# A change to a kernel

A Trainium2 kernel in raw Bass. Each change is traced through the code before it is run; then its result is given, and at the end why.

## The inputs

From the reference program:

~~~python
D_MODEL = 1024
BATCH = 1
SEQ = 256
DEPTH = 2
N_META = 16
N_MIXERS = 2
N_A_LAYERS = (DEPTH + 1) // 2
N_B_LAYERS = DEPTH // 2
DA_HEADS = 8
DA_HEAD_DIM = D_MODEL // (2 * DA_HEADS)
DA_V_DIM = 2 * DA_HEAD_DIM
Q_BLOCK = 128
SUBLN_EPS = 1e-5
RW_HEAD_DIM = 64
RW_HEADS = D_MODEL // RW_HEAD_DIM
RW_DECAY_LORA = 64
RW_AAA_LORA = 64
RW_GATE_LORA = 160
RW_N_MIX = 6
RW_LNX_EPS = 64e-5
D_FF = 2816
N_EXPERTS = 8
TOP_K = 2
D_FF_EXPERT = 3584
LN_EPS = 1e-5
DEEPNORM_ALPHA = (2.0 * DEPTH) ** 0.25
DEEPNORM_BETA = (8.0 * DEPTH) ** -0.25
N_EVEN = (DEPTH + 1) // 2
N_ODD = DEPTH // 2
MLA_HEADS = 8
MLA_Q_RANK = 384
MLA_KV_RANK = 256
MLA_NOPE = 64
MLA_ROPE = 32
MLA_V = 64
MLA_QK = MLA_NOPE + MLA_ROPE
RET_HEADS = 8
RET_DK = 64
RET_DV = 64
RET_CHUNK = 128
RET_DECAY_BASE = 5.0
GLA_HEADS = 4
GLA_DK = 128
GLA_DV = 256
GLA_GATE_RANK = 16
GLA_TAU = 16.0
GLA_CHUNK = 64
CONV_W = 3
ROPE_THETA = 10000.0
EPS = 1e-6
EVEN_OUT = MLA_HEADS * MLA_V + RET_HEADS * RET_DV
def setup_inputs(seed=0):
    out = dict(first_inputs(seed))
    for name, value in second_inputs(seed + 1).items():
        if name != "x":
            out[name + "_2"] = value
    return out
def setup_inputs(seed=0):
    import zlib
    import numpy as np
    out = dict(_drawn_inputs(seed))
    spreads = {}
    factors = {'attn_lam_k2': 5.596,
     'attn_subln_g': 2.674,
     'rw_k_k': 3.286,
     'rw_lnx_g': 3.473,
     'rw_lnx_b': 3.015,
     'mla_q_norm_2': 8.0,
     'mla_kv_norm_2': 8.0,
     'mla_q_head_norm_2': 8.0,
     'mla_k_head_norm_2': 8.0,
     'ret_out_norm_2': 18.808,
     'mix_norm_odd_2': 2.926,
     'gla_b_gate_fwd_2': 3.871,
     'gla_b_gate_bwd_2': 3.927,
     'gla_out_norm_2': 19.209,
     'ffn_conv_b_2': 13.97,
     'ffn_norm_2': 8.0}
    for name, (base, spread) in spreads.items():
        noise = np.random.default_rng([zlib.crc32(name.encode()), seed]).standard_normal(out[name].shape)
        drawn = base * np.exp(spread * noise) if base else spread * noise
        out[name] = __import__('jax').numpy.asarray(drawn.astype(out[name].dtype))
    for name, factor in factors.items():
        out[name] = (out[name] * factor).astype(out[name].dtype)
    return out
~~~

## The kernel

This version passes the check below. Parts that the changes do not touch are left out, as marked.

~~~python
import numpy as np
import concourse.bass as bass
from concourse import mybir
from contextlib import ExitStack, nullcontext
D, T0, T1, C = 1024, 272, 256, 56
FF, FE, NE = 2816, 3584, 8
ALPHA = float(4.0 ** 0.25)
LAM_INIT = 0.8 - 0.6 * float(np.exp(0.0))
BW = 3072
RING = 3
SLOTS = 2
PIECE = 1024
# ... lines 13 to 30 left out
        t += tiles_of("ffn_gu", g("ffn_w_gate", 0), 8, [(128 * f, 128)])
        t += tiles_of("ffn_gu", g("ffn_w_up", 0), 8, [(128 * f, 128)])
# ... lines 33 to 38 left out
    t += tiles_of("rw_o", g("rw_w_o", 0), 8, cuts(D, 128))
    t += tiles_of("router", g("moe_w_router", 0), 8, [(0, 8)])
# ... lines 41 to 45 left out
    t += tiles_of("e_c", w, 8, cuts(640, 128))
# ... lines 47 to 65 left out
    t += tiles_of("o_o", g("w_out_odd_2", 0), 8, cuts(D, 128))
# ... lines 67 to 136 left out
    for name, n, _ in items:
# ... lines 138 to 199 left out
        c.append((n, T0, lambda _, a=a: np.broadcast_to(a[None], (128, T0))))
# ... lines 201 to 227 left out
        key = key if isinstance(key, tuple) else (key,)
# ... lines 229 to 232 left out
    def wait_ge(self, *events):
        for sem, v in events:
            if v > self.past.get(id(sem), 0):
                self.eng.wait_ge(sem, v)
                self.past[id(sem)] = v
    def way(self):
        return Lane(self.eng, self.past)
class Counting:
    def step(self, *args, **kw):
        return self
    wait_ge = then_inc = matmul = transpose = tensor_tensor = tensor_scalar = scalar_tensor_tensor = step
# ... lines 244 to 257 left out
    def take(self, key, n=1):
        b = self.turn
        if b % n or b + n > 8:
            b = -(-b // n) * n % 8
        self.turn = (b + n) % 8
        free = [ev for k in self.held[b:b + n] if k is not None for ev in self.gone.get(k, ())]
        self.held[b:b + n] = [key] * n
        self.at[key] = b
        return b, free
    def __getitem__(self, key):
        key = key if isinstance(key, tuple) else (key,)
# ... lines 269 to 271 left out
    high, low, slot, before = {}, {}, {}, {}
# ... lines 273 to 321 left out
def build(nc, x_d, ws_d, par_d, con_d, dis_d, scn_d, rel_d, ow_d, moe_d, pos_d, out_d):
# ... lines 323 to 326 left out
    with ctx:
# ... lines 328 to 332 left out
        cc, nc_ = columns(consts())
        ring = sb("ring", [128, RING, BW])
        par_t, con_t, pos_t = sb("par", [128, np_]), sb("con", [128, nc_]), sb("pos", [128, 8], i32)
        flag_t = sb("flag", [128, 8], i32)[:, 0:1]
        xt = sb("xt", [128, 8 * T0])
        AB = 8 * T0
# ... lines 339 to 348 left out
        for key, n in (("ffn", 22 * T0), ("moe", 3 * T1), ("conv0", 22 * T1), ("conv1", 22 * T1)):
# ... lines 350 to 358 left out
        ps_t = ctx.enter_context(nc.psum_tensor("ps", [128, 8, 512], fp32))
        PS = ps_t[:, :, :]
        def par(n):
            return par_t[:, pc[n][0]:pc[n][0] + pc[n][1]]
        def con(n):
            return con_t[:, cc[n][0]:cc[n][0] + cc[n][1]]
# ... lines 365 to 380 left out
        s_in = {n: sem(f"s_in_{n}") for n in ("x", "par", "con", "pos", "dis", "scn", "rel", "ow", "moe")}
        IN_X, IN_PAR, IN_CON, IN_POS, IN_DIS, IN_SCN, IN_REL, IN_OW, IN_MOE = (
# ... lines 383 to 388 left out
        psum = Banks()
# ... lines 390 to 395 left out
        for n, (t, _, _) in enumerate(flat):
# ... lines 397 to 427 left out
        class Parts:
            def __init__(self, name, s, n, T, step, off=0):
                self.name, self.step, self.T, self.off = name, step, T, off
                self.hf, self.lf = xh[s], xl[s]
                self.h, self.l = (v[s][:, off:off + n * T].rearrange("p (n t) -> p n t", n=n) for v in (xh, xl))
            def ready(self, k):
                return dv["low", self.name, k - k % self.step]
# ... lines 435 to 443 left out
            e.matmul(out, ah, bl, start=False, stop=False)
            return e.matmul(out, al, bh, start=False, stop=stop)
# ... lines 446 to 465 stand in the diff
                wh, wl, ready = tile_parts(i)
                nk, cw = flat[i][0][2], flat[i][0][4]
                for j, (t0, tn) in enumerate(spans):
                    b, free = psum.take((name, n, j))
                    w.wait_ge(*free, *ready, *begin)
                    for k in range(nk):
                        c = slice(x.off + k * x.T + t0, x.off + k * x.T + t0 + 128)
                        if n + j == 0:
                            w.wait_ge(x.ready(k))
# ... lines 475 to 480 left out
        def colsum_pe(w, e, key, mat, src, n, T, *begin):
            b, free = psum.take(key)
            w.wait_ge(*free, IN_CON, *begin)
# ... lines 484 to 490 stand in the diff
            for n, i in enumerate(tiles[name]):
                if n == 7:
                    b, free = psum.take((key, "mean"))
# ... lines 494 to 503 stand in the diff
            for k in range(8):
                w.wait_ge(ac[key, "square", k])
                last = e.matmul(PS[:, b, 0:T], con("o1024"), tmp[:, k, :], start=k == 0, stop=k == 7)
            last.then_inc(*pe.on(key, "var"))
        def layer_norm_dve(w, e, key, src, dst, small, T, x, then=None):
# ... lines 509 to 524 left out
        def layer_norm_act(w, e, key, src, dst, tmp, small, g, bb, x, *free, then=None):
# ... lines 526 to 528 left out
            w.wait_ge(pe[key, "var"], IN_CON, IN_PAR)
            e.activation(small, PS[:, psum[key, "var"], 0:small.shape[1]], ACT.Sqrt, bias=con("eps")[:, 0:1]).then_inc(*ac.on(key, "root"))
# ... lines 531 to 539 left out
        def rms_norm_pe(w, e, key, tmp, n, T, mat):
            b, free = psum.take((key, "var"))
            w.wait_ge(*free, IN_CON)
            for k in range(n):
                w.wait_ge(ac[key, "square", k])
                last = e.matmul(PS[:, b, 0:T], con(mat), tmp[:, k, :], start=k == 0, stop=k == n - 1)
            last.then_inc(*pe.on(key, "var"))
        def rms_norm_act(w, e, key, src, dst, tmp, small, n, x, begin, free):
            for k in range(n):
                w.wait_ge(*begin)
# ... lines 550 to 557 left out
        def rms_norm_dve(w, e, key, src, dst, small, n, T, g, x, begin):
            b = psum[key, "var"]
            w.wait_ge(pe[key, "var"], dv.now(), *begin)
# ... lines 561 to 570 left out
                    low_part(w, e, x, a, dst[:, a:k + 1, :])
        def staged(n, stages):
            for step in range(n + stages - 1):
# ... lines 574 to 579 stand in the diff
        Qa, Ka, Oa = (at(i * AB, 8, T0) for i in range(3))
        VT = at(3 * AB, 3, 1024)
        o = 3 * AB + 3072
# ... lines 583 to 605 left out
        x_attn, x_ao, x_ffn = Parts("attn", 0, 8, T0, 2), Parts("attn out", 1, 8, T0, 1), Parts("ffn in", 0, 8, T0, 2)
        def attention_pe(w, e):
            w.wait_ge(dv["cleared"])
            linear_pe(w, e, "attn_qk", x_attn, T0)
# ... lines 610 to 641 left out
            def sums(i, hs):
                b, free = psum.take(("sub", i))
                w.wait_ge(*free, dv["sub row"])
                for h in hs:
                    w.wait_ge(ac["sub squares", h])
                    last = e.matmul(PS[0:8, b, 0:T0], a_row[:, 7 - h:15 - h], Qa[:, h, :], start=h == hs[0], stop=h == hs[-1])
                last.then_inc(*pe.on("sub", i))
            scores(0)
            for u in range(NUN + 3):
# ... lines 651 to 653 left out
                    values((u - 6) // 2)
                if 1 < u < NUN + 2:
                    rest(u - 2)
# ... lines 657 to 662 stand in the diff
                e.matmul(PS[:, b, 0:T0], bc(con("ident")[0:8, h:h + 1], 128), a_small[0:8, :], start=True, stop=True).then_inc(*pe.on("sub scale", h))
            residual_pe(w, e, "attn_o", x_ao, T0, "ln00", Ka)
            layer_norm_pe(w, e, "ln00", Oa, T0)
            pe.mark("attention")
        def attention_dve(w, e):
# ... lines 668 to 674 left out
            e.memset(a_row[:, 7:8], 1.0 / 128).then_inc(*dv.on("sub row"))
# ... lines 676 to 722 left out
            w.wait_ge(pe["sub", 0])
            e.tensor_scalar(a_small[0:8, :], PS[0:8, psum["sub", 0], 0:T0], 1e-5, None, ADD).then_inc(*dv.on())
            psum.gone["sub", 0] = [dv.now()]
            w.wait_ge(pe["sub", 1], dv.now())
            e.tensor_tensor(a_small[0:8, :], a_small[0:8, :], PS[0:8, psum["sub", 1], 0:T0], ADD).then_inc(*dv.on("sub eps"))
            psum.gone["sub", 1] = [dv.now()]
            w.wait_ge(ac["sub root"])
            e.reciprocal(a_small[0:8, :], a_small[0:8, :]).then_inc(*dv.on("sub scales"))
            for h in range(9):
                if h < 8:
                    w.wait_ge(pe["sub scale", h], dv.now())
                    e.scalar_tensor_tensor(out=Oa[:, h, :], in0=Oa[:, h, :], scalar=lam[:, 6:7], in1=PS[:, psum["sub scale", h], 0:T0], op0=MUL, op1=MUL).then_inc(
# ... lines 735 to 746 left out
        def attention_act(w, e):
# ... lines 748 to 757 left out
            w.wait_ge(IN_CON, IN_DIS)
            for h in range(8):
                e.activation(slope[:, h, :], con("ident"), ACT.Copy, scale=-2.0 ** (-1 - h)).then_inc(*ac.on())
# ... lines 761 to 788 left out
            def values(h):
                w.wait_ge(pe["values", h])
                e.activation(Oa[:, h, :], PS[:, psum["values", h], 0:T0], ACT.Copy).then_inc(*ac.on("values", h))
                e.activation(Qa[:, h, :], PS[:, psum["values", h], 0:T0], ACT.Square).then_inc(*ac.on("sub squares", h))
# ... lines 793 to 800 left out
            w.wait_ge(dv["sub eps"])
            e.activation(a_small[0:8, :], a_small[0:8, :], ACT.Sqrt).then_inc(*ac.on("sub root"))
            for h in range(8):
                w.wait_ge(dv["sub scaled", h], pe["scores", NUN - 1])
# ... lines 805 to 807 left out
            layer_norm_act(w, e, "ln00", Ka, X, Oa, a_small, "ln_g00", "ln_b00", x_ffn, pe["after", "attn_v"])
# ... lines 809 to 815 left out
        class Hidden:
# ... lines 817 to 819 left out
            def ready(self, k):
                return self.lows["hidden", self.name, k]
        def hidden_pool(w, e, H, f, src, ready):
            w.wait_ge(ready, ac["hidden", H.name, f])
            e.tensor_tensor(H.l[:, f, :], src, f32(H.h[:, f, :]), SUB).then_inc(*po.on("hidden", H.name, f))
        fa = arena_of["ffn"]
        f_R, f_tmp, f_small = cut(fa, 0, 8, T0), cut(fa, AB, 8, T0), cut(fa, 2 * AB, T0)
# ... lines 827 to 833 stand in the diff
        def ffn_act(w, e):
            w.wait_ge(*bar("attention"))
            for n, i in enumerate(tiles["ffn_gu"]):
                f, s = n // 2, f_sg[n // 2 % 2]
                split_high(w, e, i)
                if n % 2 == 0:
                    w.wait_ge(pe["ffn_gu", n], *([po["hidden", "ffn", f - 2]] if f > 1 else []))
                    e.activation(s[:, 0, :], PS[:, psum["ffn_gu", n], 0:T0], ACT.Sigmoid).then_inc(*ac.on("ffn sigmoid", f))
# ... lines 842 to 846 left out
            layer_norm_act(w, e, "ln01", f_R, X, f_tmp, f_small, "ln_g01", "ln_b01", None, then=first_mix_act)
            ac.mark("ffn")
        def ffn_dve(w, e):
# ... lines 850 to 853 left out
            for n, i in enumerate(tiles["ffn_gu"]):
                f, s, b = n // 2, f_sg[n // 2 % 2], psum["ffn_gu", n]
# ... lines 856 to 859 left out
                else:
                    w.wait_ge(pe["ffn_gu", n], dv.now())
                    e.tensor_tensor(s[:, 1, :], s[:, 1, :], PS[:, b, 0:T0], MUL).then_inc(*dv.on("ffn product", f))
                psum.gone["ffn_gu", n] = [dv.now()]
# ... lines 864 to 871 left out
        def ffn_pool(w, e):
            w.wait_ge(*bar("attention"))
            for f in range(len(tiles["ffn_gu"]) // 2):
                hidden_pool(w, e, H_ffn, f, f_sg[f % 2][:, 1, :], dv["ffn product", f])
            po.mark("ffn")
        Rr, Kr, KK, Vr, Yb = (at(i * AB, 8, T0) for i in range(5))
# ... lines 878 to 884 left out
        x_mix = [Parts(f"mix{m}", m % 2, 8, T0, 1) for m in range(3)]
        mix_free = ("ffn_gu", "attn_o", "rkv0")
# ... lines 887 to 892 left out
        def lora_pe(w, e, m, name):
            xs = XF[m % 2]
            for n, i in enumerate(tiles[name]):
                b, free = psum.take((name, n))
                wv, cw, ready = raw_tile(i)
                w.wait_ge(*free, ready)
# ... lines 899 to 901 left out
                pe.mark(name, n)
                block_ends(i)
# ... lines 904 to 911 stand in the diff
                    bs, free = psum.take(("kk sum",))
                    w.wait_ge(*free, IN_CON)
                w.wait_ge(ac["kk square", n])
                last = e.matmul(PS[0:16, bs, 0:T0], con("heads64")[:, 14 - 2 * n:30 - 2 * n], XS[:, n % 2, :], start=n == 0, stop=n == 7)
# ... lines 916 to 919 left out
            for k in range(8):
                b, free = psum.take(("kk", k))
                w.wait_ge(*free, dv["kk scales"])
                for p in range(2):
                    last = e.matmul(PS[64 * p:64 * p + 64, b, 0:T0], bc(con("ident")[0:16, 2 * k + p:2 * k + p + 1], 64), ns16[0:16, :], start=True, stop=True)
# ... lines 925 to 955 left out
        def first_mix_act(w, e, n):
            if n < 8:
                w.wait_ge(ac["ln01", "out", n], dv["own share"], *([dv["low", "mix0", n - 4]] if n > 3 else []))
# ... lines 959 to 961 left out
        def project_dve(w, e):
# ... lines 963 to 969 left out
            def step(m, k):
# ... lines 971 to 990 left out
            e.reciprocal(ns16[0:16, :], ns16[0:16, :]).then_inc(*dv.on("kk scales"))
# ... lines 992 to 996 left out
        def project_act(w, e):
            first_mix_act(w, e, 8)
            w.wait_ge(*bar("ffn"))
            for m, dst in enumerate((Rr, Kr, Vr)):
                for n, i in enumerate(tiles[f"rkv{m}"]):
# ... lines 1002 to 1007 left out
                    w.wait_ge(pe[f"rkv{m}", n])
                    e.activation(dst[:, n, :], PS[:, psum[f"rkv{m}", n], 0:T0], ACT.Copy).then_inc(*ac.on(f"rkv{m}", n))
# ... lines 1010 to 1107 left out
        def scan_pe(w, e):
            w.wait_ge(ac["project"], IN_SCN)
            def steps(n):
                d = dirs[n]
                for hf in range(2):
                    for name, src in (("w2", HW), ("a2", HA)):
                        for i in range(4):
                            b, free = psum.take((name, n, hf, i))
                            w.wait_ge(*free)
                            c = 128 * (4 * hf + i)
                            e.matmul(PS[:, b, 0:T0], sn(name)[64 * n:64 * n + 64, c:c + 128], src[64 * n:64 * n + 64, :], start=True, stop=True).then_inc(
# ... lines 1119 to 1124 stand in the diff
                    c0, cn = CH[c]
                    cs = slice(c0, c0 + cn)
                    for q in range(2):
# ... lines 1128 to 1136 left out
                        if q == 0:
                            b, free = psum.take(("Vt", *u), 2)
                            w.wait_ge(*free)
                            for i, p in HEADS:
                                last = e.matmul(PS[turned(i, p, cn), bank(b, i), col(i)], Vr[own(p), i, cs], con("ident")[own(p), own(p)], start=True, stop=True)
# ... lines 1142 to 1258 left out
        def scan_act(w, e):
            w.wait_ge(IN_SCN, IN_PAR)
            def steps(n):
# ... lines 1262 to 1285 left out
                def identity(ci):
                    if ci < NC:
                        w.wait_ge(*([pe["N", n, ci - 1]] if ci else [dv["prepared", n, 1]]))
# ... lines 1289 to 1328 left out
            def bonus():
                for k in range(8):
                    for n, v in ((0, VV[:, k, :]), (1, va1)):
                        w.wait_ge(pe["out a", n, k], dv["prepared", 1, 1], *([dv["out b", k - 1]] if n and k else []))
# ... lines 1333 to 1350 left out
        def scan_dve(w, e):
# ... lines 1352 to 1355 left out
            def steps(n):
                d = dirs[n]
                for hf in range(2):
# ... lines 1359 to 1362 left out
                    for i in range(4):
# ... lines 1364 to 1367 left out
                        e.tensor_tensor_scan(cum, sn(f"begin{n}"), ld, 0.0, MUL, ADD).then_inc(*dv.on())
# ... lines 1369 to 1391 left out
                    e.scalar_tensor_tensor(out=A, in0=kk, scalar=-1.0, in1=t1, op0=MUL, op1=MUL).then_inc(*dv.on("prepared", n, hf))
# ... lines 1393 to 1437 left out
                            e.tensor_tensor(d.S, d.S, decay, MUL).then_inc(*dv.on("S", *u))
                        else:
                            e.tensor_tensor(pairs(d.S), eights(b), pairs(decay), MUL).then_inc(*dv.on("S", *u))
# ... lines 1441 to 1454 left out
            def bonus():
                for k in range(8):
# ... lines 1457 to 1466 left out
                    e.scalar_tensor_tensor(out=va, in0=va, scalar=par("r_k")[:, k:k + 1], in1=Rr[:, k, :], op0=MUL, op1=MUL).then_inc(*dv.on("quad", k))
# ... lines 1468 to 1485 left out
        x_ro = Parts("rwkv out", 0, 8, T0, 1)
        def out_pe(w, e):
            w.wait_ge(*bar("scan"))
            for k in range(8):
                b, free = psum.take(("centred", k))
                w.wait_ge(*free, IN_CON)
                e.matmul(PS[:, b, 0:T0], con("centre"), Yb[:, k, :], start=True, stop=True).then_inc(*pe.on("centred", k))
            b, free = psum.take(("y var",))
            w.wait_ge(*free)
            for k in range(8):
# ... lines 1496 to 1506 stand in the diff
            w.wait_ge(*bar("scan"))
            for k in range(8):
# ... lines 1509 to 1511 left out
            w.wait_ge(pe["y var"], IN_CON)
            e.activation(rs[0:16, :], PS[0:16, psum["y var",], 0:T0], ACT.Sqrt, bias=con("eps")[0:16, 2:3]).then_inc(*ac.on("y root"))
            for k in range(8):
                w.wait_ge(dv["gated", k])
                high_part(e, x_ro, k, Yb[:, k:k + 1, :])
            for i in tiles["rw_o"]:
                split_high(w, e, i)
            layer_norm_act(w, e, "ln10", Rr, X, Kr, at(2 * AB, T0), "ln_g10", "ln_b10", None)
            ac.mark("out")
        def out_dve(w, e):
# ... lines 1522 to 1529 left out
            e.reciprocal(rs[0:16, :], rs[0:16, :]).then_inc(*dv.on("y scales"))
# ... lines 1531 to 1541 left out
            for n, i in enumerate(tiles["rw_o"]):
                split_low(w, e, i)
                w.wait_ge(pe["rw_o", n])
                e.scalar_tensor_tensor(out=Rr[:, n, :], in0=X[:, n, :], scalar=ALPHA, in1=PS[:, psum["rw_o", n], 0:T0], op0=MUL, op1=ADD).then_inc(
# ... lines 1546 to 1549 left out
        def out_pool(w, e):
            w.wait_ge(*bar("scan"))
            w.wait_ge(IN_CON)
            e.tensor_copy(heads_out[0:16], bc(con("ident")[0:16, 0:16, None], 16, 64)).then_inc(*po.on("heads out"))
            po.mark("out")
        T = T1
        XA = 8 * T
# ... lines 1557 to 1563 left out
        def take(*shape):
            nonlocal moe_o
            v = cut(moe_ar, moe_o, *shape)
            moe_o += int(np.prod(shape))
            return v
        m_con = take(nm)
        iota, before, ones = (m_con[:, mc[n][0]:mc[n][0] + 128] for n in ("iota", "lt", "ones"))
# ... lines 1571 to 1589 left out
        i_router = tiles["router"][0]
# ... lines 1591 to 1606 left out
        def gathered(e):
            return [v[e % 2][:, 0:1024].rearrange("p (k t) -> p k t", k=8) for v in (xh, xl)]
        def routed(e):
            return [v[e % 2][:, 0:1024].rearrange("p (a b) -> p a b", a=2) for v in (xh, xl)]
        def router_pe(w, e):
            _, bi, x0 = flat[i_router]
            wv = ring[:, bi % RING, x0:x0 + 64].rearrange("p (k c) -> p k c", k=8)
            banks = []
            for j in range(2):
# ... lines 1616 to 1623 stand in the diff
                        last.then_inc(*pe.on("logits", j))
            for j in range(2):
                b, free = psum.take(("by token", j), 2)
                w.wait_ge(*free)
# ... lines 1628 to 1633 stand in the diff
            e.matmul(PS[:, b, 8:16], ones, s8[:, 0, :], start=True, stop=False)
# ... lines 1635 to 1643 stand in the diff
                for j in range(2):
                    for v in (xh, xl):
                        last = e.matmul(PS[:, b + d // 4, 128 * (d % 4):128 * (d % 4) + 128], by_token(v, j)[:, 128 * d:128 * d + 128],
# ... lines 1647 to 1651 left out
        def router_dve(w, e):
# ... lines 1653 to 1665 left out
            w.wait_ge(ac["router exp"])
# ... lines 1667 to 1672 left out
            for j in range(2):
# ... lines 1674 to 1677 left out
                w.wait_ge(dv.now(), IN_CON)
                e.tensor_tensor(g2[:, j], g2[:, j], con("before").rearrange("p (e j) -> p e j", e=8), MUL).then_inc(*dv.on())
# ... lines 1680 to 1694 left out
            w.wait_ge(pe["places"])
            e.tensor_copy(m_pos, PS[:, psum["places"], 0:24]).then_inc(*dv.on())
# ... lines 1697 to 1711 left out
            w.wait_ge(ac["gathered high"])
            e.tensor_tensor(routed(0)[1], PS[:, b:b + 2, :], f32(routed(0)[0]), SUB).then_inc(*dv.on("gathered low"))
            psum.gone["gathered",] = [dv.now()]
            dv.mark("router")
        def router_act(w, e):
            w.wait_ge(dv["logits less max"])
            e.activation(lg, lg, ACT.Exp).then_inc(*ac.on("router exp"))
            for j in range(2):
                src = PS[:, psum["by token", j]:psum["by token", j] + 2, :]
                w.wait_ge(pe["by token", j], pe["after", "rw_o"])
                e.activation(by_token(xh, j).rearrange("p (n c) -> p n c", n=2), src, ACT.Copy).then_inc(*ac.on("by token", j))
            for i, (a, z) in enumerate(SLICES):
                w.wait_ge(loaded_moe(0, i), pe["block", flat[tiles["rw_o"][-1]][1]])
# ... lines 1725 to 1730 left out
            w.wait_ge(pe["gathered"])
            e.activation(routed(0)[0], PS[:, psum["gathered",]:psum["gathered",] + 2, :], ACT.Copy).then_inc(*ac.on("gathered high"))
# ... lines 1733 to 1738 left out
        def few_pe(w, e):
# ... lines 1740 to 1746 left out
            def gather(x):
                w.wait_ge(vf["chosen", x], *([vf["x low", x - 1]] if x > 1 else []), *([vf["scattered", x - 3, 1]] if x > 2 else []))
                gather_pe(e, 6, x).then_inc(*pf.on("gathered", x))
# ... lines 1750 to 1797 left out
        def few_act(w, e):
# ... lines 1799 to 1802 left out
            def gather(x):
                w.wait_ge(pf["gathered", x], *([pf["up", NF * (x - 1) - 1, 1]] if x > 1 else []))
                e.activation(routed(x)[0], PS[:, 6:8, :], ACT.Copy).then_inc(*af.on("x high", x))
# ... lines 1806 to 1970 left out
        def experts(w, e, s, few, s_few, many, s_many):
            w.wait_ge(*bar("router"))
            end = s.on("experts")
# ... lines 1974 to 1983 left out
                e.nop().then_inc(*end)
        X2 = cut(xt, 0, 8, T)
# ... lines 1986 to 1991 stand in the diff
                for j in range(2):
                    w.wait_ge(dv["normed", p // 2, j])
# ... lines 1994 to 2000 left out
        def moe_end_dve(w, e):
            w.wait_ge(*bar("experts"), IN_PAR)
# ... lines 2003 to 2026 left out
        def moe_end_act(w, e):
            w.wait_ge(pe["experts"], IN_PAR, IN_CON)
            split_high(w, e, "after moe", pieces=(0, 1))
            w.wait_ge(*bar("experts"))
            e.activation(row[:, 10:11], con("o1024")[:, 0:1], ACT.Sqrt).then_inc(*ac.on())
            for j in range(2):
                w.wait_ge(dv["minus mean", j])
                e.activation(row_squares[:, j, :], YA[:, j, :], ACT.Square, bias=row[:, 2 + j:3 + j], accum_out=row[:, 4 + j:5 + j]).then_inc(*ac.on("row squares", j))
            w.wait_ge(ac["row squares", 1])
            e.activation(row[:, 6:8], row[:, 4:6], ACT.Sqrt, scale=1.0 / 1024, bias=con("eps")[:, 0:1]).then_inc(*ac.on("row root"))
# ... lines 2037 to 2049 left out
        def moe_end_pool(w, e):
            w.wait_ge(*bar("experts"))
            po.mark("moe")
        class Scaled:
# ... lines 2054 to 2071 left out
            def scale_act(self, w, e):
                w.wait_ge(pe[self.key, "var"], IN_CON)
                e.activation(self.scale, PS[:, psum[self.key, "var"], 0:T], ACT.Sqrt, bias=con("eps")[:, 1:2]).then_inc(*ac.on(self.key, "root"))
# ... lines 2075 to 2096 left out
        QM, KM = at(o, 2, 8, 96), at(o + 1536, 2, 8, 96)
# ... lines 2098 to 2122 left out
        heads = {"k": (KM, "n_kh", 0), "q": (QM, "n_qh", 2)}
# ... lines 2124 to 2149 left out
            e.tensor_tensor(x2, p[2], p[3], ADD).then_inc(*s.on())
        def even_pe(w, e):
            for n, i in enumerate(tiles["e_c"]):
# ... lines 2153 to 2158 stand in the diff
            b, free = psum.take(("low rank",))
            w.wait_ge(*free, IN_CON)
            for a, (norm, n, mat) in enumerate(((n_q, 3, "o384"), (n_kv, 2, "o256"))):
                for j in range(2):
                    for k in range(n):
                        w.wait_ge(ac[norm.key, "square", k])
                        last = e.matmul(PS[:, b, 2 * a + j:2 * a + j + 1], norm.tmp[:, k, 128 * j:128 * j + 128], con(mat)[:, 0:1], start=k == 0, stop=k == n - 1)
            last.then_inc(*pe.on("low rank"))
            for n in range(1, 4):
                linear_tile_pe(w, e, "e_g", n, tiles["e_g"][n], x_even, T)
# ... lines 2169 to 2171 left out
            for j in range(2):
                for q in range(2):
                    b, free = psum.take(("ret turned", j, q))
                    w.wait_ge(*free, po["keys and queries"])
                    for h in range(4):
                        last = tr(e, PS[:, b, 128 * h:128 * h + 128], RQK[:, j, 512 * q + 128 * h:512 * q + 128 * h + 128])
# ... lines 2178 to 2183 stand in the diff
                        w.wait_ge(*free, dv["heads", a])
                        for h in range(4):
                            last = tr(e, PS[0:96, b, 128 * h:128 * h + 128], M[:, j, 4 * q + h, :])
# ... lines 2187 to 2216 left out
            def rscore(g):
                b, free = psum.take(("ret score", g), 2)
                w.wait_ge(*free, ac["ret turned", 1, 1])
                for j in range(2):
                    for c in range(2):
                        rows = slice(64 * c, 64 * c + 64)
                        last = e.matmul(PS[:, b + c, T * j:T * j + T], RF[rows, 4 + g, 128 * j:128 * j + 128], RF[rows, g, :], start=True, stop=True)
                last.then_inc(*pe.on("ret score", g))
            def rvalues(g):
                b, free = psum.take(("ret values", g))
# ... lines 2227 to 2231 left out
                last.then_inc(*pe.on("ret values", g))
            rscore(0)
            mvalues(3)
            for g in range(4):
# ... lines 2236 to 2247 stand in the diff
                e.matmul(PS[:, b, 0:T], head_rows[0:8, 2 * k:2 * k + 2, :].rearrange("p a b -> p (a b)"), e_small[0:8, :], start=True, stop=True).then_inc(*pe.on("ret scale", k))
            linear_pe(w, e, "e_o", x_eo, T)
            pe.mark("even")
        def even_act(w, e):
            for n in range(4):
# ... lines 2253 to 2255 left out
                if n < 2:
                    split_high(w, e, tiles["e_c"][n])
            n_even.scale_act(w, e)
            for n, i in enumerate(tiles["e_c"]):
# ... lines 2260 to 2285 left out
            e.activation(lr_scale, PS[:, psum["low rank",], 0:4], ACT.Sqrt, bias=con("eps")[:, 1:2]).then_inc(*ac.on("low rank root"))
            psum.gone["low rank",] = [ac.now()]
            def head_root(a):
                m = heads[a][2]
                w.wait_ge(dv["head sums", a])
                e.activation(ss[:, 1, m:m + 2], ss[:, 0, m:m + 2], ACT.Sqrt, scale=1.0 / 96, bias=con("eps")[:, 1:2]).then_inc(*ac.on("head roots", a))
# ... lines 2292 to 2301 left out
            for j in range(2):
                e.activation(head_squares[j], QM[:, j], ACT.Square).then_inc(*ac.on("head squares", "q", j))
# ... lines 2304 to 2314 left out
            for j in range(2):
                e.activation(head_squares[j], KM[:, j], ACT.Square).then_inc(*ac.on("head squares", "k", j))
            head_root("k")
            for j in range(2):
                for q in range(2):
                    w.wait_ge(pe["ret turned", j, q])
                    e.activation(RF[:, 4 * q:4 * q + 4, 128 * j:128 * j + 128], PS[:, psum["ret turned", j, q], :].rearrange("p (h t) -> p h t", h=4), ACT.Copy).then_inc(
# ... lines 2322 to 2358 left out
            def rvalues(g):
                w.wait_ge(pe["ret values", g])
                e.activation(TMP[:, 4 + g, :], PS[:, psum["ret values", g], 0:T], ACT.Square).then_inc(*ac.on("ret square", g))
                e.activation(OR[:, g, :], PS[:, psum["ret values", g], 0:T], ACT.Copy).then_inc(*ac.on("ret values", g))
# ... lines 2363 to 2369 left out
            w.wait_ge(pe["ret squares"])
            e.activation(e_small[0:8, :], PS[0:8, psum["ret squares",], 0:T], ACT.Sqrt, bias=con("eps")[0:8, 1:2]).then_inc(*ac.on("ret root"))
            psum.gone["ret squares",] = [ac.now()]
            for k in range(4):
                w.wait_ge(dv["ret out", k])
# ... lines 2375 to 2379 left out
        def even_dve(w, e):
            w.wait_ge(dv.now(), IN_POS, IN_CON)
            e.tensor_copy(posf[:, 0:2], pos_t[:, 0:2]).then_inc(*dv.on())
            def angle(i):
# ... lines 2384 to 2386 left out
                for j in range(2):
                    e.tensor_scalar(a[:, j, :], con(f"inv{hlf}"), posf[:, j:j + 1], None, MUL).then_inc(*dv.on())
# ... lines 2389 to 2405 left out
            for n, i in enumerate(tiles["e_c"]):
                split_low(w, e, i)
                w.wait_ge(pe["e_c", n], dv["n_even", "scale"])
                e.tensor_tensor(CQ[:, n, :], PS[:, psum["e_c", n], 0:T], e_small, MUL).then_inc(*dv.on(low_rank[n][0].key, "input", low_rank[n][1]))
# ... lines 2410 to 2456 left out
            def head_sums(a, j):
                m = heads[a][2] + j
                w.wait_ge(ac["head squares", a, j])
# ... lines 2460 to 2506 left out
            def distances(g):
                D = Dt[g % 3]
                w.wait_ge(pe["ret values", g - 3] if g > 2 else pe["mla values", 3] if g else pe["mla p", 7])
# ... lines 2510 to 2518 left out
            for g in range(4):
# ... lines 2520 to 2522 left out
                w.wait_ge(pe["ret score", g], ac["decays", g])
# ... lines 2524 to 2527 left out
            for k in range(4):
                w.wait_ge(ac["ret values", k])
                e.scalar_tensor_tensor(out=CR[:, k, :], in0=OR[:, k, :], scalar=par("n_ret")[:, k:k + 1], in1=RG[:, k, :], op0=MUL, op1=MUL).then_inc(*dv.on())
            w.wait_ge(ac["ret root"])
            e.reciprocal(e_small[0:8, :], e_small[0:8, :]).then_inc(*dv.on("ret scales"))
            for k in range(4):
                w.wait_ge(pe["ret scale", k], dv.now())
                e.tensor_tensor(CR[:, k, :], CR[:, k, :], PS[:, psum["ret scale", k], 0:T], MUL).then_inc(*dv.on("ret out", k))
# ... lines 2536 to 2546 left out
        def even_pool(w, e):
# ... lines 2548 to 2554 left out
            e.tensor_copy(head_rows[0:8], bc(con("ident")[0:8, 0:8, None], 8, 64)).then_inc(*po.on("head rows"))
# ... lines 2556 to 2559 left out
        squares, c_scale = cut(ca, 0, 8, T), cut(ca, XA, T)
# ... lines 2561 to 2678 left out
        n_odd = Scaled("n_odd", X2, x_odd, squares, g_small)
# ... lines 2680 to 2682 left out
        def odd_pe(w, e):
            rms_norm_pe(w, e, "n_odd", squares, 8, T, "o1024")
            for n, i in enumerate(tiles["o_qk"]):
                linear_tile_pe(w, e, "o_qk", n, i, x_odd, T)
# ... lines 2687 to 2689 left out
            linear_pe(w, e, "o_a", x_odd, T)
            i = tiles["gg"][0]
            wh, wl, ready = tile_parts(i)
            w.wait_ge(*ready, x_lr.ready(1))
            for n in range(2):
                for h in range(4):
                    b, free = psum.take(("decay", n, h))
                    w.wait_ge(*free)
                    c = slice(512 * n + 128 * h, 512 * n + 128 * h + 128)
# ... lines 2699 to 2704 stand in the diff
                w.wait_ge(*free)
                for c in range(4):
                    rows = slice(64 * (c % 2), 64 * (c % 2) + 64)
                    for h in range(4):
                        k = 256 * (c // 2) + 64 * h
                        last = e.matmul(PS[rows, b, k:k + 64], Bcs[n][:, h, 64 * c:64 * c + 64], QCs[n][:, h, 64 * c:64 * c + 64], start=True, stop=True)
# ... lines 2711 to 2719 left out
            def state(i):
                w.wait_ge(*([dv["gla state", i - 1]] if i > 1 else [ac["gla state"]] if i else [*free, ac["keys turned", 1, 1]]))
                for h in range(4):
                    for n in range(2):
                        c = (i, 3 - i)[n]
                        rows = slice(64 * (c % 2), 64 * (c % 2) + 64)
                        last = e.matmul(PS[:, bs + 2 * n + h // 2, 256 * (h % 2):256 * (h % 2) + 256], KDTs[n][rows, c // 2, 128 * h:128 * h + 128],
                                        GV[rows, c // 2, 256 * h:256 * h + 256], start=True, stop=True)
# ... lines 2728 to 2739 left out
            for j in range(2):
                for h in range(4):
                    for v in range(2):
                        for c in (2 * j, 2 * j + 1):
                            rows = slice(64 * (c % 2), 64 * (c % 2) + 64)
                            e.matmul(PS[:, bo + c, 128 * h + 64 * v:128 * h + 64 * v + 64], GV[rows, j, 256 * h + 128 * v:256 * h + 128 * v + 128],
                                     AT[rows, j, h, :], start=h + v == 0, stop=False)
# ... lines 2747 to 2751 left out
            b, free = psum.take(("gla squares",))
            w.wait_ge(*free, IN_CON)
            for h in range(4):
                w.wait_ge(ac["gla square", h])
# ... lines 2756 to 2766 stand in the diff
            n_odd.scale_act(w, e)
            for i in tiles["o_qk"]:
                split_high(w, e, i)
# ... lines 2770 to 2830 left out
            w.wait_ge(pe["gla squares"])
            e.activation(g_rs[0:4, :], PS[0:4, psum["gla squares",], 0:T], ACT.Sqrt, bias=con("eps")[0:4, 1:2]).then_inc(*ac.on("gla root"))
# ... lines 2833 to 2835 left out
            for n, i in enumerate(tiles["o_o"]):
# ... lines 2837 to 2839 left out
        def odd_dve(w, e):
# ... lines 2841 to 2906 left out
            for n in range(2):
                w.wait_ge(ac["gla exp 3", n], dv.now())
                e.tensor_tensor(Bcs[n], GK, Exs[n], MUL).then_inc(*dv.on("gla ready", n))
# ... lines 2910 to 2915 left out
            e.copy_predicated(at_, bc(con("gm1")[:, None, :], 8, 64).bitcast(u32), score[1]).then_inc(*dv.on("gla scores"))
# ... lines 2917 to 2941 left out
            e.reciprocal(g_rs[0:4, :], g_rs[0:4, :]).then_inc(*dv.on("gla scales"))
            w.wait_ge(pe["gla scales"])
# ... lines 2944 to 2951 left out
            for n, i in enumerate(tiles["o_o"]):
                split_low(w, e, i)
                w.wait_ge(pe["o_o", n])
                e.tensor_tensor(X2[:, n, :], X2[:, n, :], PS[:, psum["o_o", n], 0:T], ADD).then_inc(*dv.on("n_ffn1", "input", n))
# ... lines 2956 to 3009 left out
        def sp_program(w, e):
            e.dma_start(xt[:, :].rearrange("p (n t) -> p n t", n=8), x_d).then_inc(s_in["x"], 16)
            off = 0
            for bi, (b, n) in enumerate(blocks):
# ... lines 3014 to 3039 left out
                if bi == 1:
                    e.dma_start(con_t[:, :], con_d).then_inc(s_in["con"], 16)
# ... lines 3042 to 3093 left out
~~~

## The check

Each version is built for the chip and then run in the instruction-level simulator with its race detector on. The run must end, and the outputs must be finite and agree with the reference within bounds. A version can fail by a data race, a semaphore race, a deadlock, NaN or inf, wrong values, a read of memory that it has not written, or a refusal by the build. The simulator fills memory that was never written with NaN and refuses most reads of bytes that still belong to an earlier tile. The race detector takes semaphore waits and drains, with what follows from them, as order. Queue order serves between TensorE's matmuls and transposes, except in the row-tile case below; on another engine it does not order a compute instruction's write after an earlier compute instruction's read, whatever the distance. It also counts as data races, when nothing orders them, two engines on one PSUM bank and 32-partition quadrant, reads included; two matmuls from different row tiles of one tiling mode into one bank and quadrant; and two Pool instructions in which different Q7 cores both read or both write the same 16 partitions, the cores being counted from each operand's start partition. A wait on an engine's compute instruction covers its earlier compute instructions. Most reads of SBUF or PSUM bytes last written under another tensor's name are refused, padding included.

## Change 1, to the kernel above

~~~diff
--- before.py
+++ after.py
@@ -446,20 +446,30 @@
         def tr(e, out, in_):
             k = in_.shape[0]
             return e.transpose(out, in_, con("ident")[0:k, 0:k])
-        def linear_tile_pe(w, e, name, n, i, x, T, *begin, rows=128):
+        def warm_pe(w, e, key, n):
+            b, free = psum.take(("warm", key))
+            w.wait_ge(*free, IN_CON)
+            def fill(n):
+                for _ in range(n):
+                    e.matmul(PS[:, b, 0:256], con("o1024"), con_t[:, WARM:WARM + 256], start=True, stop=True)
+            fill(n)
+            return fill
+        def linear_tile_pe(w, e, name, n, i, x, T, *begin, rows=128, fill=None, each=0):
             wh, wl, ready = tile_parts(i)
             nk = flat[i][0][2]
             b, free = psum.take((name, n))
             w.wait_ge(*free, *ready, *begin)
             for k in range(nk):
                 if n == 0:
+                    if fill and k and k % x.step == 0:
+                        fill(each)
                     w.wait_ge(x.ready(k))
                 last = mm3(e, PS[:, b, 0:T], wh[0:rows, k, :], wl[0:rows, k, :], x.h[0:rows, k, :], x.l[0:rows, k, :], k == 0, k == nk - 1)
             last.then_inc(*pe.on(name, n))
             block_ends(i)
-        def linear_pe(w, e, name, x, T, *begin, rows=128):
+        def linear_pe(w, e, name, x, T, *begin, rows=128, fill=None, each=0):
             for n, i in enumerate(tiles[name]):
-                linear_tile_pe(w, e, name, n, i, x, T, *begin, rows=rows)
+                linear_tile_pe(w, e, name, n, i, x, T, *begin, rows=rows, fill=fill, each=each)
             pe.mark("after", name)
         def linear_t_pe(w, e, name, x, spans, *begin):
             for n, i in enumerate(tiles[name]):
@@ -484,7 +494,7 @@
             for k in range(n):
                 last = e.matmul(PS[:, b, 0:T], con(mat), src[:, k, :], start=k == 0, stop=k == n - 1)
             last.then_inc(*pe.on(*key))
-        def residual_pe(w, e, name, x, T, key, src):
+        def residual_pe(w, e, name, x, T, key, src, fill=None, each=0):
             def mean(k):
                 w.wait_ge(dv[key, "residual", k])
                 return e.matmul(PS[:, b, 0:T], con("o1024"), src[:, k, :], start=k == 0, stop=k == 7)
@@ -494,10 +504,11 @@
                     w.wait_ge(*free, IN_CON)
                     for k in range(6):
                         mean(k)
-                linear_tile_pe(w, e, name, n, i, x, T)
+                linear_tile_pe(w, e, name, n, i, x, T, fill=fill, each=each)
             pe.mark("after", name)
             mean(6)
             mean(7).then_inc(*pe.on(key, "mean"))
+            warm_pe(w, e, (key, "centring"), 2)
         def layer_norm_pe(w, e, key, tmp, T):
             b, free = psum.take((key, "var"))
             w.wait_ge(*free)
@@ -574,6 +585,7 @@
                 for j in range(stages - 1, -1, -1):
                     if 0 <= step - j < n:
                         yield j, step - j
+        WARM = cc["o128"][0]
         X = cut(xt, 0, 8, T0)
         QT = [(0, 128), (128, 128), (256, 16)]
         THIRDS = [0, 384, 768]
@@ -657,6 +669,7 @@
                 if u == NUN + 1:
                     sums(0, range(6))
             sums(1, range(6, 8))
+            warm_pe(w, e, "sub scale", 6)
             for h in range(8):
                 b, free = psum.take(("sub scale", h))
                 w.wait_ge(*free, dv["sub scales"], IN_CON)
@@ -827,7 +840,7 @@
         f_sg = [cut(fa, 2 * AB + T0 + 2 * T0 * i, 2, T0) for i in range(2)]
         H_ffn = Hidden("ffn", T0)
         def ffn_pe(w, e):
-            linear_pe(w, e, "ffn_gu", x_ffn, T0)
+            linear_pe(w, e, "ffn_gu", x_ffn, T0, fill=warm_pe(w, e, "ln00", 11), each=3)
             residual_pe(w, e, "ffn_d", H_ffn, T0, "ln01", f_R)
             layer_norm_pe(w, e, "ln01", f_tmp, T0)
             pe.mark("ffn")
@@ -904,8 +917,9 @@
                 yield
             pe.mark("after", name)
         def project_pe(w, e):
+            fill = warm_pe(w, e, "ln01", 15)
             for m in range(2):
-                linear_pe(w, e, f"rkv{m}", x_mix[m], T0)
+                linear_pe(w, e, f"rkv{m}", x_mix[m], T0, fill=None if m else fill, each=2)
             for n, i in enumerate(tiles["rkv2"]):
                 linear_tile_pe(w, e, "rkv2", n, i, x_mix[2], T0)
                 if n == 0:
@@ -1119,6 +1133,8 @@
                                 *pe.on(name, n, hf, i))
                         yield
                     yield
+                if n == 0:
+                    warm_pe(w, e, "prepared", 20)
                 w.wait_ge(dv["prepared", n, 1], IN_CON)
                 for ci, c in enumerate(d.order):
                     u = (n, ci)
@@ -1496,11 +1512,12 @@
                 w.wait_ge(ac["y square", k])
                 last = e.matmul(PS[0:16, b, 0:T0], con("heads64")[:, 14 - 2 * k:30 - 2 * k], SQ[:, k, :], start=k == 0, stop=k == 7)
             last.then_inc(*pe.on("y var"))
+            warm_pe(w, e, "y scale", 7)
             for k in range(8):
                 b, free = psum.take(("y scale", k))
                 w.wait_ge(*free, dv["y scales"], po["heads out"])
                 e.matmul(PS[:, b, 0:T0], heads_out[0:16, 2 * k:2 * k + 2, :].rearrange("p a b -> p (a b)"), rs[0:16, :], start=True, stop=True).then_inc(*pe.on("y scale", k))
-            residual_pe(w, e, "rw_o", x_ro, T0, "ln10", Rr)
+            residual_pe(w, e, "rw_o", x_ro, T0, "ln10", Rr, fill=warm_pe(w, e, "rw_o", 0), each=1)
             layer_norm_pe(w, e, "ln10", Kr, T0)
             pe.mark("out")
         def out_act(w, e):
@@ -1616,8 +1633,11 @@
                 b, free = psum.take(("logits", j))
                 w.wait_ge(*free, loaded(bi))
                 banks.append(b)
+            fill = warm_pe(w, e, "router", 7)
             for k in range(8):
                 w.wait_ge(ac["ln10", "out", k])
+                if k:
+                    fill(1)
                 for j, b in enumerate(banks):
                     last = e.matmul(PS[:, b, 0:8], Xm[:, k, 128 * j:128 * j + 128], wv[:, k, :], start=k == 0, stop=k == 7)
                     if k == 7:
@@ -1628,6 +1648,7 @@
                 for d in range(8):
                     last = tr(e, PS[:, b + d // 4, 128 * (d % 4):128 * (d % 4) + 128], Xm[:, d, 128 * j:128 * j + 128])
                 last.then_inc(*pe.on("by token", j))
+            fill(3)
             b, free = psum.take(("places",))
             w.wait_ge(*free, IN_MOE, dv["gates"])
             e.matmul(PS[:, b, 0:8], before, s8[:, 0, :], start=True, stop=True)
@@ -1635,9 +1656,11 @@
             e.matmul(PS[:, b, 8:16], before, s8[:, 1, :], start=False, stop=True)
             e.matmul(PS[:, b, 16:24], ones, s8[:, 0, :], start=True, stop=False)
             e.matmul(PS[:, b, 16:24], ones, s8[:, 1, :], start=False, stop=True).then_inc(*pe.on("places"))
+            fill(6)
             b, free = psum.take(("gathered",), 2)
             w.wait_ge(*free, dv["chosen"], dv["by token", 1])
             gather_pe(e, b, 0).then_inc(*pe.on("gathered"))
+            fill(7)
             pe.mark("router")
         def gather_pe(e, b, x):
             for d in range(8):
@@ -1986,6 +2009,7 @@
         x_even = Parts("even", 1, 8, T, 1)
         def moe_end_pe(w, e):
             w.wait_ge(*bar("experts"))
+            warm_pe(w, e, "experts", 18)
             for p in range(4):
                 b, free = psum.take(("summed", p))
                 w.wait_ge(*free)
@@ -2153,6 +2177,8 @@
                 linear_tile_pe(w, e, "e_c", n, i, x_even, T)
                 if n == 1:
                     rms_norm_pe(w, e, "n_even", TMP, 8, T, "o1024")
+                if n == 2:
+                    warm_pe(w, e, "e_c", 9)
             n_even.by_token_pe(w, e)
             linear_t_pe(w, e, "e_t", x_even, SP2)
             linear_tile_pe(w, e, "e_g", 0, tiles["e_g"][0], x_even, T)
@@ -2178,6 +2204,7 @@
                     last.then_inc(*pe.on("ret turned", j, q))
             for a in ("q", "k"):
                 M = heads[a][0]
+                warm_pe(w, e, ("heads", a), 9 if a == "q" else 11)
                 for j in range(2):
                     for q in range(2):
                         b, free = psum.take(("mla turned", a, j, q))
@@ -2236,12 +2263,14 @@
                 if g < 3:
                     rscore(g + 1)
                 rvalues(g)
+            warm_pe(w, e, "ret squares", 1)
             b, free = psum.take(("ret squares",))
             w.wait_ge(*free)
             for k in range(4):
                 w.wait_ge(ac["ret square", k])
                 last = e.matmul(PS[0:8, b, 0:T], con("heads64")[:, 14 - 2 * k:22 - 2 * k], TMP[:, 4 + k, :], start=k == 0, stop=k == 3)
             last.then_inc(*pe.on("ret squares"))
+            warm_pe(w, e, "ret scales", 5)
             for k in range(4):
                 b, free = psum.take(("ret scale", k))
                 w.wait_ge(*free, dv["ret scales"], po["head rows"])
@@ -2699,6 +2728,7 @@
                     mm3(e, PS[:, b, 0:T], wh[0:16, 0, c], wl[0:16, 0, c], x_lr.h[0:16, n, :], x_lr.l[0:16, n, :], True, True).then_inc(*pe.on("decay", n, h))
             block_ends(i)
             linear_pe(w, e, "o_g", x_odd, T)
+            warm_pe(w, e, "gla ready", 5)
             for n in range(2):
                 w.wait_ge(dv["gla ready", n])
                 b, free = psum.take(("gla score", n))
@@ -2756,11 +2786,13 @@
                 for v in range(2):
                     last = e.matmul(PS[0:4, b, 0:T], con("s256")[:, 3 - h:7 - h], g_TMP[:, 2 * h + v, :], start=h + v == 0, stop=h + v == 4)
             last.then_inc(*pe.on("gla squares"))
+            warm_pe(w, e, "gla scales", 4)
             b, free = psum.take(("gla scales",), 2)
             w.wait_ge(*free, dv["gla scales"])
             for h in range(4):
                 last = e.matmul(PS[:, b + h // 2, T * (h % 2):T * (h % 2) + T], bc(con("ident")[0:4, h:h + 1], 128), g_rs[0:4, :], start=True, stop=True)
             last.then_inc(*pe.on("gla scales"))
+            warm_pe(w, e, "o_o", 4)
             linear_pe(w, e, "o_o", x_oo, T)
             pe.mark("odd")
         def odd_act(w, e):
~~~

### Trace

**Step 1. The hunks in order.**
- `warm_pe` takes one PSUM bank under `("warm", key)`, waits for `free` and `IN_CON`, and returns a closure `fill(n)`. Each fill matmul writes columns 0:256 of that bank with `start=True` and touches no semaphore. `linear_tile_pe` and `linear_pe` gain `fill` and `each`.
- `residual_pe` passes `fill` on and ends with a warm of 2.
- `WARM = cc["o128"][0]`.
- Warms before "sub scale" (6), in `ffn_pe` (11, then 3 each) and in `project_pe` (15, then 2 each).
- Warms before "prepared" for n == 0 (20), before "y scale" (7), and for `rw_o` (0, then 1 each).
- `router_pe`: one bank is taken after the logits banks. Fills are 7 at once, 1 per k, 3 before "places", 6 before "gathered", 7 after "gathered".
- `moe_end_pe` (18); `e_c` (9); heads (9 and 11); "ret squares" (1); "ret scales" (5); "gla ready" (5); "gla scales" (4); `o_o` (4).

**Step 2. Operands.** Is `e.matmul(PS[:, b, 0:256], con("o1024"), con_t[:, WARM:WARM + 256], ...)` legal? Both inputs are in SBUF, and the output is 256 fp32 columns, 1 KiB of a 2 KiB bank. One DMA, `e.dma_start(con_t[:, :], con_d)`, writes the whole of `con_t`, and `w.wait_ge(*free, IN_CON)` stands before the first read. Whether 256 columns remain after `o128` depends on `consts()`, which is mostly left out. `WARM` is bound while the build body runs, before the engine programs that use it.

**Step 3. Taking a bank and never recording a release.** `take` collects `self.gone.get(k, ())` for the old holders. The warm take therefore waits for the previous holder's readers. The next taker finds key `("warm", ...)`, which no printed line puts in `gone`, so the warm bank adds nothing to its `free`. Nobody but TensorE touches the dummy result, and TensorE matmuls complete in program order. Taking over a warm bank is safe, provided that no fill for it is issued later. The one-shot warms (sub scale, prepared, y scale, moe_end, `e_c`, heads, ret, gla, `o_o`, centring) discard the closure, so they meet that proviso.

**Step 4. Closures kept in linear layers.** In `ffn_pe`, say the warm takes bank 3. Tile n = 0 takes bank 4. Its `fill(3)` calls come at k = 2, 4, 6 because `x_ffn.step` is 2, and they go to bank 3. For n = 1 and later, `if n == 0` shuts the fills off, so bank 3 may be reused. A fill between two accumulating matmuls of tile 0 sits in another bank, so its `start=True` clears no written-bits of bank 4. In `project_pe`, `fill=None if m else fill` limits it to `rkv0` tile 0, again with one take in between. For `rw_o`, n = 0 likewise takes one bank after the warm, and the means are taken only at n = 7. These uses hold.

**Step 5. The router's closure lives longer. Is its bank retaken?** The takes in order are logits 0, logits 1, warm, by token 0 (2 banks), by token 1 (2), places (1), gathered (2). Let the turn be t at entry.

With t = 0:
- logits take 0 and 1, warm takes 2, and the turn is 3.
- by token 0: 3 % 2 is not zero, so b = 4, banks 4 and 5.
- by token 1: banks 6 and 7, turn 0.
- places: bank 0, turn 1.
- gathered: 1 rounds up to 2, banks 2 and 3. Bank 2 is the warm bank.

With t = 1:
- logits 1 and 2, warm 3, by token 4 and 5, then 6 and 7.
- places 0, then gathered rounds 1 up to 2, banks 2 and 3. Bank 3 is the warm bank.

**Step 6. The general case, including wraps.** Step 5 must not rest on a lucky turn.
- t = 6: logits 6 and 7, warm 0, by token 2, 3 and 4, 5, places 6, gathered 7 → 8 % 8 = 0, banks 0 and 1; warm is 0.
- t = 7: logits 7 and 0, warm 1, by token 2, 3 and 4, 5, places 6, gathered 0 and 1; warm is 1.
- Even t gives warm t+2 and gathered t+2, t+3. Odd t gives warm t+2 and gathered t+1, t+2.

All turns are taken modulo 8, and every one collides. The router's entry turn is hidden but does not matter.

**Step 7. Which fills come after the retake?** `fill(3)` precedes "places" and `fill(6)` precedes the gathered take. Neither logits, by token nor places shares the warm bank, so both are harmless. The last one follows `gather_pe(e, b, 0).then_inc(*pe.on("gathered"))`: `fill(7)` writes columns 0:256 of one of the two gathered banks, on all 128 partitions.

**Step 8. Who reads those banks?** `router_act` does `w.wait_ge(pe["gathered"])` and then reads `PS[:, psum["gathered",]:psum["gathered",] + 2, :]`. `router_dve` waits for `ac["gathered high"]` and reads `PS[:, b:b + 2, :]`. Does either wait cover the seven fills? The "gathered" increment hangs on the gather's last matmul, issued before them, and a wait covers only that instruction and earlier ones. In the other direction, `fill` contains no wait: the closure is a bare loop of `e.matmul`. So a TensorE write and a ScalarE read of one bank in all four quadrants have nothing between them, and the later VectorE read is also unordered with the fills. The Trainium skill's PSUM page names exactly this pairing, TensorE write against ScalarE read on a bank × quadrant, as a collision.

**Step 9. Values as a second effect.** The gathered tokens for expert 0 in 256 columns would be replaced by products of constants if the fills land before the read. That gives wrong numbers too, but the unordered pair exists on every schedule.

**Step 10. Remaining places.** In the scan, `warm_pe(w, e, "prepared", 20)` runs once for n == 0, before the pair takes; a shifted turn is handled by rounding in `take`. Most of the later scan takes are left out. The `e_c` warm comes after tile 2, whose group is already closed. The `gla ready` warm is before the score takes. The added waits are for `IN_CON` and for `free`, which names readers of older banks; no new cycle shows in the printed lines.

**Step 11. Weighing.** The fault met first is the final `fill(7)` in `router_pe`: it writes a bank already handed to "gathered" while ScalarE and VectorE read it with no ordering, whatever the turn. Corrupted expert input is the second consequence. The forecast is a data race on that PSUM bank.

Verdict before the run: it fails with a data race (chance of passing: 3 in 100).

### Result

The version failed with a data race.

~~~text
PsumBankConflict: PSUM bank conflict (core 0): Activation READ(ps) and the earlier PE WRITE(ps) both use PSUM bank 6, partitions 0-31, and nothing orders them: the earlier instruction is PE instruction #8172 and engine Activation is only synchronized with PE instructions through #8165.
Prior Instruction I-8867 :  PE Matmult out=[dt.float32@ps_set+3072:[[4096, 128], [1, 256]]] in=[dt.float32@con_set+256:[[1304, 128], [1, 256]], dt.float32@con_set+128:[[1304, 128], [1, 128]]] start_tensor_calc=True stop_tensor_calc=True tile_size=(128, 128) tile_position=(0, 0) 
Current Instruction I-46542 : ACT Activation wait:S[s_pe_done]>=556 out=[dt.float32r@xh0_set:[[2288, 128], [1, 1024]]] in=[dt.float32@ps_set+3072:[[4096, 128], [1, 1024]], 0, 1, 0] func=ActivationFunctionType.Copy  update:S[s_act_done]++1
~~~

## Trying a fix

Steps 5 to 8 found it. The prior write is the last `fill(7)`: PE #8166 to #8172, seven matmuls past #8165, into bank 6, offset 3072 over 512. The Activation read is "gathered high". The late fills need a bank "gathered" does not own.

~~~diff
--- before.py
+++ after.py
@@ -1657,5 +1657,5 @@
             e.matmul(PS[:, b, 16:24], ones, s8[:, 0, :], start=True, stop=False)
             e.matmul(PS[:, b, 16:24], ones, s8[:, 1, :], start=False, stop=True).then_inc(*pe.on("places"))
-            fill(6)
+            fill = warm_pe(w, e, "gathered", 6)
             b, free = psum.take(("gathered",), 2)
             w.wait_ge(*free, dv["chosen"], dv["by token", 1])
~~~

The warm bank being 6 puts the entry turn at 4, so logits hold 4 and 5, and places retakes 4. The new warm takes 5, "gathered" keeps 6 and 7, and the turn afterwards stays 0. Bank 5's logits were very likely read before `dv["gates"]`, which PE has already awaited. No printed take reuses bank 5 before `fill(7)`. The remaining risk is a fault in a later warm that this race hid. Chance of passing: 83 in 100.

The patched version passed the check.

The check reported no unordered access in the patched version, which was not run on a chip. The patch cures the fault: six and seven fills stay, on a bank beside the "gathered" pair for every entry turn, since "places" always takes an even bank. It adds only that bank's release waits. That the logits are read before `dv["gates"]` rests on left-out lines. The other kept closures stop within their first tile.

## Why change 1 failed

The deciding rule, from the check and the PSUM page of the Trainium skill, is that two engines may not touch one bank and quadrant unordered. A wait on an engine's compute instruction covers that instruction and the engine's compute instructions before it.

Before the change, the gather's last matmul carried the increment and no TensorE write to the pair followed it in `router_pe`.

A chip could be harmed: the PSUM page reports status 1004 and wrong data for such collisions, and `start=True` fills can also overwrite the gathered values (not run).

The trace in hindsight. Steps 5 to 8 decided it and hold: every entry turn makes the gathered pair include the warm bank, and the seven fills come after the increment. The result fixes the turn at 4, which the trace left open. Step 2's doubt about 256 columns after `o128` is settled: the dummy operand starts at column 256 of a 1304-column row and ends at 512. Step 10 rested partly on left-out scan takes; the patched version shows no fault there under the check. Step 9's overwritten values were not run separately; the patched version moves these fills to another bank, so it lacks that fault too.

To carry over. When a helper hands back a closure that writes a PSUM bank from a rotating allocator, count the takes between its creation and its last call. If the bank has come round, check that the new holder's reader is ordered with that call, and that the call overwrites nothing which that reader still needs.
